# A change to a kernel

A Trainium2 kernel in raw Bass. Each change is traced through the code before it is run; then its result is given, and at the end why.

## The inputs

From the reference program:

~~~python
D_MODEL = 1024
BATCH = 1
SEQ = 512
DEPTH = 2
N_MEM = 256
D_FF = 2816
EPS = 1e-6
ROPE_THETA = 10000.0
GLA_HEADS = 4
GLA_DK = 64
GLA_DV = 128
GLA_RANK = 16
GLA_TAU = 16.0
GLA_CHUNK = 64
GLA_WIDTH = GLA_HEADS * GLA_DV
S5_GROUP = 16
S5_WIDTH = D_MODEL - GLA_WIDTH
S5_GROUPS = S5_WIDTH // S5_GROUP
S5_STATE = 64
S5_DT_MIN = 0.001
S5_DT_MAX = 0.1
ATT_HEADS = 8
ATT_KV_HEADS = 2
ATT_HEAD_DIM = D_MODEL // ATT_HEADS
IDX_HEADS = 8
IDX_DIM = 64
TOPK_MAX = 256
Q_BLOCK = 128
XA_HEADS = 4
XA_HEAD_DIM = D_MODEL // XA_HEADS
N_EVEN = (DEPTH + 1) // 2
N_ODD = DEPTH // 2
EV_SIZES = (GLA_HEADS * GLA_DK, GLA_HEADS * GLA_DK, GLA_WIDTH, GLA_WIDTH, GLA_RANK, S5_WIDTH)
OD_SIZES = (ATT_HEADS * ATT_HEAD_DIM, ATT_KV_HEADS * ATT_HEAD_DIM, ATT_KV_HEADS * ATT_HEAD_DIM,
            IDX_HEADS * IDX_DIM, IDX_DIM, IDX_HEADS)
EV_IN = sum(EV_SIZES)
OD_IN = sum(OD_SIZES)
kernel_name = "hybrid_gla_s5_dsa_macaron_memxattn"
~~~

The reference program's inputs, by name, type and shape:

~~~text
x: float32 [1, 512, 1024]
mem: float32 [1, 256, 1024]
positions: int32 [1, 512]
ffn1_norm: float32 [2, 1024]
ffn1_w_gate: float32 [2, 1024, 2816]
ffn1_w_up: float32 [2, 1024, 2816]
ffn1_w_down: float32 [2, 2816, 1024]
mix_norm: float32 [2, 1024]
ev_w_in: float32 [1, 1024, 2064]
ev_w_out: float32 [1, 1024, 1024]
gla_w_alpha: float32 [1, 16, 256]
gla_b_alpha: float32 [1, 256]
gla_norm: float32 [1, 128]
s5_lambda_re: float32 [1, 32, 64]
s5_lambda_im: float32 [1, 32, 64]
s5_log_dt: float32 [1, 32]
s5_B_re: float32 [1, 32, 64, 16]
s5_B_im: float32 [1, 32, 64, 16]
s5_C_re: float32 [1, 32, 16, 64]
s5_C_im: float32 [1, 32, 16, 64]
s5_D: float32 [1, 32, 16]
s5_w_glu: float32 [1, 512, 512]
s5_b_glu: float32 [1, 512]
od_w_in: float32 [1, 1024, 2120]
od_w_out: float32 [1, 1024, 1024]
xa_norm: float32 [2, 1024]
mem_norm: float32 [1024]
xa_wq: float32 [2, 1024, 1024]
xa_wk: float32 [2, 1024, 1024]
xa_wv: float32 [2, 1024, 1024]
xa_wo: float32 [2, 1024, 1024]
ffn2_norm: float32 [2, 1024]
ffn2_w_gate: float32 [2, 1024, 2816]
ffn2_w_up: float32 [2, 1024, 2816]
ffn2_w_down: float32 [2, 2816, 1024]
final_norm: float32 [1024]
~~~

## The kernel

This version passes the check below. Parts that the changes do not touch are left out, as marked.

~~~python
from contextlib import ExitStack
import numpy as np
import concourse.bass as bass
from concourse import mybir
F32 = mybir.dt.float32
F32R = mybir.dt.float32r
I32 = mybir.dt.int32
ALU = mybir.AluOpType
ACT = mybir.ActivationFunctionType
AX = mybir.AxisListType
P = 128
T = 512
D = 1024
KC = D // P
MEM = 256
FF = 2816
FC = FF // P
# ... lines 18 to 42 left out
FFN_AT = [0, 125, 191, 315]
# ... lines 44 to 66 left out
BANKS = [2, 4, 3, 5]
DOWN_BANKS = [0, 2, 4, 3, 5, 6, 7, 1]
DOWN_FIRST = [5, 6, 7, 0, 1, 2, 3, 4]
# ... lines 70 to 76 stand in the diff
EV_V_BANKS = [2, 3, 0, 4]
GO_BANKS = [2, 4, 6, 7]
def kv_bank(l, t):
# ... lines 80 to 92 left out
NORM_TO = [0, 1, 1, 1, 0, 1, 1, 1]
FFN_NORM = [0, 3, 4, 7]
CONSTANTS_AT, TABLES_AT = [2, 3, 4, 5, 6, 7], 5
OUT_NORM = [2, 3, 6, 7]
SEVEN = {0: 10, 1: 3, 2: 4, 3: 3}
# ... lines 98 to 101 left out
SECOND_BANK = 1
SCRATCH_BANK, TURN_BANK = 0, 1
FIRST_T, SECOND_T = 264, 248
LEAD = FIRST_T - SECOND_T
# ... lines 106 to 116 left out
LOGITS = [(qb, hd + e) for qb, hd in ((3, 0), (2, 0), (3, 2), (2, 2), (3, 4), (2, 4), (3, 6), (2, 6),
                                      (1, 0), (1, 2), (1, 4), (1, 6)) for e in range(2)]
LOGIT_TILES = range(3, 9)
# ... lines 120 to 127 left out
V_BALPHA = 81
V_D = 83
V_BGLU = 87
# ... lines 131 to 151 left out
A_SC = A_ODV + 2 * T
# ... lines 153 to 173 left out
def build_trunk(nc, xT, memT, pos, vecs, w_alpha, s5b, s5bt, s5c, blocks, mats, mask, rows, stream, out):
    with ExitStack() as ctx:
# ... lines 176 to 178 left out
        def S(name):
            if name not in sems:
                sems[name] = ctx.enter_context(nc.semaphore(name))
            return sems[name]
        ps = ctx.enter_context(nc.psum_tensor("ps", [P, 8, T], F32))
        h = sb("h", [P, KC, T])
        X = [sb(f"x{i}", [P, KC, 2, T], F32R) for i in range(2)]
        WU = sb("w_split", [P, 14, HALF], F32R)
        W = WU[:, 0:8, :].rearrange("p (s q h) n -> p s q (h n)", s=2, q=2)
# ... lines 188 to 190 left out
        tg = sb("tg", [P, 2, T])
        tu = sb("tu", [P, 2, T])
        sg = sb("sg", [P, 2, T])
        sq_all = sb("sq", [P, 2 * T + LEAD])
        sq = sq_all[:, 0:2 * T].rearrange("p (q t) -> p q t", q=2)
        rstd = sb("rstd", [P, T])
        std = sb("std", [P, T])
# ... lines 198 to 200 left out
        ones = sb("ones", [P, P])
        ones_r = sb("ones_r", [P, P], F32R)
        sc5 = sb("sc5", [P, 48])
        powers = sb("powers", [P, 14, 16])
        tiny = sb("tiny", [P, 4, 16])
        col = sb("col", [P, 64])
        epsc = sb("epsc", [P, 2])
        t3 = sb("t3", [P, HALF])
        s5_tables = nc.dram_tensor("s5_tables", (4, P, 2 * T), F32, kind="Internal").ap()
        ident = mat[:, 0, :]
# ... lines 211 to 219 left out
        def area(at, n=T):
# ... lines 221 to 235 left out
        def split_p(hd, mc, part):
            return X[hd // 2][:, 4 + 2 * (hd % 2) + mc, part, :]
# ... lines 238 to 243 stand in the diff
            return vec[:, V_GAIN + 8 * n + k:V_GAIN + 8 * n + k + 1]
        def quarter(half, q):
            return slice(half * HALF + q * HALF // 2, half * HALF + (q + 1) * HALF // 2)
        split_ready = S("split_ready")
# ... lines 248 to 265 left out
        second = ps[:, SECOND_BANK, 0:FIRST_T]
# ... lines 267 to 278 left out
        def _(sp):
            def load(b, s, half):
                c = slice(half * HALF, (half + 1) * HALF)
                src = stream[b] if isinstance(b, int) else stream[bass.ds(b, 1)].rearrange("a p n -> p (a n)")
                sp.dma_start(raw[:, s, c], src[:, c]).then_inc(S(f"raw{s}{'ab'[half]}"), 16)
            def reload(b, s, half):
                sp.wait_ge(split_ready if half else S("half_split"), b - 1)
                load(b, s, half)
            def piece(b, half, q):
                c = quarter(half, q)
                sp.dma_start(raw[:, b, c], stream[b][:, c]).then_inc(
                    S(f"raw{b}{'ab'[half]}") if q else S(f"piece{b}{'ab'[half]}"), 16)
            def tokens(at, n):
                sp.dma_start(h[:, at:at + n, :], xT[:, at:at + n, :]).then_inc(S(f"x_in{at}"), 16)
# ... lines 293 to 312 left out
            def seven(f, p):
                g, u, n = FFN_AT[f] + 2 * p, FFN_AT[f] + 2 * p + 1, 3 * (seven_of(f, p) - 1)
                again = p > SEVEN[f]
                sp.wait_ge(S("half_split"), g - 1)
                if again:
                    sp.wait_ge(S("w_sum"), n + 1)
                load(g, g % 2, 0)
                sp.wait_ge(S("half_split"), u - 1)
                load(u, u % 2, 0)
                if again:
                    sp.wait_ge(split_ready, g - 1)
                    sp.wait_ge(S("w_sum"), n + 2)
                else:
                    sp.wait_ge(split_ready, u - 1)
                load(u, u % 2, 1)
                sp.wait_ge(split_ready, u - 1 if again else g - 1)
                if again:
                    sp.wait_ge(S("w_sum"), n + 3)
                load(g, g % 2, 1)
            first = 2
            for f in sorted(SEVEN):
                plain(first, FFN_AT[f] + 2 * SEVEN[f])
                for p in range(SEVEN[f], FC + 1):
# ... lines 336 to 344 stand in the diff
                s, c = b % 2, slice(half * HALF, (half + 1) * HALF)
                pool.wait_ge(S(f"raw{s}{'ab'[half]}"), 16 * (b // 2 + 1))
                if b >= 2:
                    pool.wait_ge(S("block_done") if half else S("half_done"), b - 1)
                if b not in HIGH_ON_ACT:
                    pool.tensor_scalar(W[:, s, 0, c], raw[:, s, c], 1.0, 0.0, ALU.mult, ALU.add
# ... lines 351 to 355 left out
                lo, hi, x = W[:, s, 1, c], W[:, s, 0, c], raw[:, s, c]
                if b == EV_AT + 4:
                    lo, hi, x = (by_rank(a)[:, :, i * RANK:(i + 1) * RANK] for a, i in ((hi, 1), (hi, 0), (x, 0)))
                pool.tensor_tensor(lo, x, hi.bitcast(F32), ALU.subtract
                                   ).then_inc(split_ready if half else S("half_split"), 1)
            def by_rank(x):
                return x.rearrange("p (k j) -> p k j", j=P)
            def split_piece(b, half, q):
# ... lines 364 to 373 left out
                pool.tensor_tensor(W[:, b, 1, c], raw[:, b, c], W[:, b, 0, c].bitcast(F32), ALU.subtract
                                   ).then_inc((split_ready if half else S("half_split")) if q else S("quarter"), 1)
# ... lines 376 to 379 left out
            def seven_prepare(f, p):
# ... lines 381 to 391 left out
                pool.tensor_tensor(t3[:], raw_of(f, "B22"), raw_of(f, "B12"), ALU.subtract).then_inc(S("w_sum3"), 1)
# ... lines 393 to 395 left out
            def seven_product(f, p):
                pool.wait_ge(S("silu"), FC * f + p + 1)
                pool.wait_ge(S("up_ready"), FC * f + p + 1)
                pool.tensor_tensor(hid[:, p, :], sg[:, p % 2, :], tu[:, p % 2, :], ALU.mult).then_inc(S("hid_done"), 1)
            b = 2
            while b < N_BLOCKS:
# ... lines 402 to 409 left out
                n = 2 if b in PAIRS else 1
                for half in range(2):
# ... lines 412 to 426 stand in the diff
                           X[x][:, k, 0, :], X[x][:, k, 1, :], start, stop)
            def mean_square(n):
                pe.wait_ge(*((S("ones_set"), 1) if n == 0 else (S("std_ready"), n)))
                def turn_over(count):
                    for _ in range(count):
                        pe.matmul(ps[:, 2, 0:P], ones[:], ones[:], start=True, stop=True)
                if n == 0:
                    pe.wait_ge(S("sq_added"), 8)
# ... lines 435 to 466 stand in the diff
                if free is not None:
                    pe.wait_ge(*free)
                for k in range(KC):
                    if k == KC // 2:
                        m.then_inc(S("half_done"), 1)
                        pe.wait_ge(split_ready, b + 1)
                    if beside is not None:
                        beside(k)
                    m = tile_k(bank, slot, x, k, k == 0, k == KC - 1)
                m.then_inc(S("block_done"), 1)
            def project(n, at, nt, x, free_sem, free_base, per, waits0, waits1, between=None, beside=None):
# ... lines 478 to 481 left out
                for k in range(KC):
                    if k == KC // 2 and n:
                        pe.wait_ge(split_ready, at + 2)
# ... lines 485 to 498 left out
                    for t in range(min(2, nt)):
                        if n == 0 and k % 4 == 2:
                            pe.wait_ge(split_ready if k == 6 else S("half_split"), t + 1)
# ... lines 502 to 519 left out
                full, first = (nt - 4) // 4, 1
# ... lines 521 to 525 left out
                if between is not None:
# ... lines 527 to 531 left out
                    first = 2
# ... lines 533 to 540 left out
            def ffn(f):
                n, at = FFN_NORM[f], FFN_AT[f]
                x, xo = NORM_TO[n], 1 - NORM_TO[n]
                w0 = [(S("h_ready"), 8 * (n - 1) + (3 if f == 2 else 6))] if n else []
                w1 = [(S("h_ready"), 8 * n)] if n else []
# ... lines 546 to 550 left out
                dn = at + 2 * FC
                order = DOWN_FIRST_SEVEN if f in SEVEN else DOWN_FIRST
                def down_k(slot, d4, b, nn, start, stop):
                    at = order.index(nn) if start else nn
# ... lines 555 to 561 stand in the diff
                    for i, nn in enumerate(order if first else range(8)):
                        if i == 4:
                            m.then_inc(S("half_done"), 1)
                            pe.wait_ge(split_ready, b + 1)
                        if first and nn == 0:
                            pe.wait_ge(S("std_ready"), n + 1)
                        if first and nn == 1 and f not in SEVEN:
                            pe.wait_ge(S("hid_done"), FC * (f + 1))
                        if first and nn == 1 and f in SEVEN:
                            pe.wait_ge(S("gate_ready"), FC * (f + 1) - 1)
                        if first and nn == 7 and f in SEVEN:
                            pe.wait_ge(S("gate_ready"), FC * (f + 1))
                        m = down_k(slot, d4, b, nn, first, False)
                    m.then_inc(S("block_done"), 1)
                lo0 = X_LO_HID[f]
                for d in range(4):
                    down(dn + d, (dn + d) % 2, d, lo0 + d + 1, d == 0)
                with pe.Fori(1, 5) as i:
                    for s in range(4):
# ... lines 581 to 586 stand in the diff
                    m = down_k((dn + 20) % 2, 0, 0, nn, False, False)
                    if nn in (3, 4):
                        m.then_inc(S("half_done"), 1)
                    if nn == 7:
                        m.then_inc(S("block_done"), 1)
                    m = down_k((dn + 21) % 2, 1, 0, nn, False, True)
                    m.then_inc(S("down_out") if nn < 7 else S("block_done"), 1)
            def seven(f, p):
                x, at = NORM_TO[FFN_NORM[f]], FFN_AT[f] + 2 * p
                q, n = seven_of(f, p), 4 * seven_at(f)
                c11, c21, c12, _ = gate_up(p)
                first = p == SEVEN[f]
                def tokens(i, j):
                    t = slice(0, FIRST_T) if i == 1 else slice(FIRST_T, T)
                    return lambda k, part: X[x][:, 4 * (j - 1) + k, part, t]
                def summed(name):
                    return lambda k, part: held_chunk(f, name, part, k)
                def product(dst, name, moving, start=False, stop=False):
                    for k in range(4):
                        c = slice(k * P, (k + 1) * P)
                        wh, wl = (unit(f, name, part)[:, c] for part in range(2))
# ... lines 608 to 624 left out
                pe.wait_ge(split_ready, at + 1)
# ... lines 626 to 634 left out
                pe.wait_ge(split_ready, at + 2)
                if not first:
                    pe.wait_ge(S("m_joined"), 3 * q)
                product(second, "B21", tokens(1, 2), start=True, stop=True).then_inc(S("half_done"), 1)
# ... lines 639 to 641 left out
            def out_proj(o, chunks, lo, n_prev_free, beside=None):
# ... lines 643 to 645 left out
                for t in range(8):
# ... lines 647 to 650 left out
                    if t >= 4:
                        pe.wait_ge(S("h_ready"), 8 * (n - 1) + t - 3)
                    for k in range(KC):
                        if k == KC // 2:
                            m.then_inc(S("half_done"), 1)
                            pe.wait_ge(split_ready, b + 1)
# ... lines 657 to 669 left out
            def kv_tile(l, t, beside=None):
# ... lines 671 to 677 left out
                if t < 8:
                    for k in range(KC):
                        if k == KC // 2:
                            m.then_inc(S("half_done"), 1)
                            pe.wait_ge(split_ready, b + 1)
# ... lines 683 to 687 left out
                else:
                    q = t % 2
                    for kk in range(4):
                        if kk == 2:
                            m.then_inc(S("half_done"), 1)
                            pe.wait_ge(split_ready, b + 1)
# ... lines 694 to 863 left out
            def s5_outputs(q):
# ... lines 865 to 869 left out
                for r in (3, 0, 1, 2):
                    for c in range(2):
                        for jj in range(4):
# ... lines 873 to 876 left out
                            if r == 3:
                                m = pe.matmul(out_r[:, at:at + NK], w, x, start=False, stop=False,
                                              skip_group_check=True)
# ... lines 880 to 917 left out
            def logit_pair(j):
                qb, first = LOGITS[2 * j]
# ... lines 920 to 1061 left out
            def rank_tile():
# ... lines 1063 to 1065 left out
                for k in range(KC):
                    if k == KC // 2:
                        m.then_inc(S("half_done"), 1)
                        pe.wait_ge(split_ready, b + 1)
# ... lines 1070 to 1114 left out
            cross(0, 2, [(S("h_ready"), 14)], [(S("h_ready"), 16)])
# ... lines 1116 to 1120 left out
            def od_fill(n):
                for _ in range(n):
                    if kv_at[0] < 16:
                        kv_tile(1, kv_at[0])
                        kv_at[0] += 1
            attention(od_fill)
            out_proj(2, [(0, k) for k in range(4)] + [(1, k) for k in range(4, 8)], [X_LO_ATT + 7] * 4 + [X_LO_ATT + 8] * 4, [(S("att_s"), 8)])
# ... lines 1128 to 1135 stand in the diff
            def chain(ins, wait=True):
                step[0] += 1
                ins.then_inc(S("act_step"), 1)
                if wait:
                    act.wait_ge(S("act_step"), step[0])
            def hi(dst, src, count, **kw):
                act.activation(dst, src, ACT.Copy, **kw).then_inc(S("x_hi"), 1)
            def token_operands(n, k):
                if k < 4:
                    act.activation(gained[:, k, :], h[:, k, :], ACT.Copy, scale=gain(n, k)).then_inc(S("gained"), 1)
                else:
                    act.activation(gained[:, k, 0:FIRST_T], h[:, k, 0:FIRST_T], ACT.Copy, scale=gain(n, k)
                                   ).then_inc(S("gained"), 1)
                for c in {4: [] if n == 4 else [4], 5: [4, 5] if n == 4 else [5]}.get(k, [k] if k > 5 else []):
                    act.activation(token_sum[:, c - 4, :], h[:, c, FIRST_T:T], ACT.Copy, scale=gain(n, c)
                                   ).then_inc(S("gained"), 1)
            def norm(n, between=None):
                to = NORM_TO[n] if n < 8 else None
                if n == 0:
                    act.wait_ge(S("ones_set"), 1)
                    act.activation(col[:, 0:1], ones[:, 0:1], ACT.Square)
                    act.wait_ge(S("vec_in"), 16)
                    for k in range(KC):
                        if k in X_PIECES:
                            act.wait_ge(S(f"x_in{k}"), 16)
                        hi(X[to][:, k, 0, :], h[:, k, :], 0, scale=gain(0, k))
                        if k < 4:
# ... lines 1163 to 1165 left out
                            act.activation(W[:, 1, 0, c], raw[:, 1, c], ACT.Copy).then_inc(S("piece_high"), 1)
                    for k in range(KC):
                        act.activation(area(k * T) if k else ps[:, SSQ_BANK, :], h[:, k, :], ACT.Square
# ... lines 1169 to 1176 stand in the diff
                    act.wait_ge(S("h_ready"), 8 * (n - 1) + k + 1)
                    if to is not None:
                        if n in (1, 4, 5) and k >= 4:
                            f = {1: 0, 4: 1, 5: 2}[n]
                            act.wait_ge(S("block_done"), FFN_AT[f] + FFN_BLOCKS - (2 if k < 6 else 0))
                        if n in (2, 6) and k >= 4:
# ... lines 1183 to 1194 stand in the diff
                if n == 0:
                    act.wait_ge(S("eps_set"), 2)
                if 0 < n < 8:
                    act.wait_ge(S("sq_added"), 8 * n + 8)
# ... lines 1199 to 1216 stand in the diff
                    act.dma_start(area(A_MEM, 4 * T).rearrange("p (k m) -> p k m", m=MEM), memT
                                  ).then_inc(S("mem_in0"), 16)
# ... lines 1219 to 1224 stand in the diff
                    act.wait_ge(S("gate_ready"), i * 2 + (FC * f + s + 1))
                    act.activation(sg[:, s, :], tg[:, s, :], ACT.Silu).then_inc(S("silu"), 1)
                def table(q):
# ... lines 1228 to 1233 left out
                    chain(act.activation(sn, m, ACT.Sin, scale=TWO_PI_BELOW))
                    chain(act.activation(m, m, ACT.Abs))
                    chain(act.activation(c, m, ACT.Sin, scale=-TWO_PI_BELOW, bias=epsc[:, 1:2]))
# ... lines 1237 to 1242 left out
                dn = at + 2 * FC
                def part(d, d4, used):
                    if used is not None:
                        act.wait_ge(S("block_done"), used)
                    ch = [6, 7, 4, 5][d4]
                    act.activation(X[xo][:, ch:ch + 1, 0, :], hid[:, d, :], ACT.Copy).then_inc(S("x_hi"), 1)
# ... lines 1249 to 1282 left out
            def sums_high(f, names):
                for name in names:
                    i = 4 * seven_at(f) + ["S1", "S2", "S4", "S3"].index(name)
                    act.wait_ge(S("s_sum"), i + 1)
                    if name in ("S4", "S3"):
                        act.wait_ge(S("ssq_done"), FFN_NORM[f] + 1)
                    act.activation(held(f, name, 0), token_sum, ACT.Copy
                                   ).then_inc(S("s_hi"), 1)
            def seven(f, silu, table):
# ... lines 1292 to 1301 left out
                def high(p, name):
# ... lines 1303 to 1318 left out
                    act.activation(unit(f, name, 0), src, ACT.Copy).then_inc(S("u_hi"), 1)
# ... lines 1320 to 1396 left out
            def gla_log():
# ... lines 1398 to 1400 left out
                for p in range(2):
                    m = act.activation(g[:, p * T:(p + 1) * T], ps[:, 6 + p, :], ACT.Abs,
                                       bias=vec[:, V_BALPHA + p:V_BALPHA + p + 1])
# ... lines 1404 to 1421 left out
            def gla():
                def kv(t):
                    kv_out(0, t)
                def square(hd):
                    act.wait_ge(S("go_mm"), hd + 1)
                    if hd >= 2:
                        act.wait_ge(S("gms_mm"), hd - 1)
                    act.activation(sq[:, hd % 2, :], ps[:, GO_BANKS[hd], :], ACT.Square).then_inc(S("gsq"), 1)
                def root(hd):
                    act.wait_ge(S("gms_mm"), hd + 1)
                    if hd >= 1:
                        act.wait_ge(S("grstd"), hd)
                    act.activation(std[:], ps[:, hd % 2, :], ACT.Sqrt, bias=epsc[:, 0:1], scale=float(KC)
                                   ).then_inc(S("gstd"), 1)
# ... lines 1436 to 1504 left out
            def s5():
# ... lines 1506 to 1520 left out
                for tt in range(4):
                    act.activation(val[:, tt, :], ps[:, EV_V_BANKS[tt], :], ACT.Copy,
                                   scale=col[:, 16 + tt:17 + tt]).then_inc(S("gla_v"), 1)
            def glu():
                for n in range(4):
# ... lines 1526 to 1528 left out
                    act.activation(sg[:, n % 2, :], ps[:, GLU_BANKS[n], :], ACT.Sigmoid,
                                   bias=vec[:, V_BGLU + n:V_BGLU + n + 1]).then_inc(S("glu_sig"), 1)
# ... lines 1531 to 1571 left out
            def attention(fill):
# ... lines 1573 to 1589 left out
                def copy(i, kc):
# ... lines 1591 to 1594 left out
                    act.activation(area(A_PT + kc * T), ps[:, 6 + nt % 2, :], ACT.Copy).then_inc(S("att_t"), 1)
# ... lines 1596 to 1620 left out
            def cross(l):
# ... lines 1622 to 1630 left out
                def copies(hd):
                    for mc in range(2):
                        act.wait_ge(S("xa_tr"), 8 * l + 2 * hd + mc + 1)
                        act.activation(split_p(hd, mc, 0), ps[:, BANKS[2 + mc], :], ACT.Copy).then_inc(S("xa_t"), 1)
                def value(hd):
                    if hd == 2:
                        act.wait_ge(S("block_done"), XQ_AT[l] + 8)
                    act.activation(split_v(hd, 0), value_of(hd), ACT.Copy).then_inc(S("xv_hi"), 1)
# ... lines 1639 to 1678 left out
            norm(2, lambda k: kv_out(0, 9 + k) if k in (2, 4, 6) else None)
            cross(0)
            norm(3)
            act.dma_start(area(A_POS + T).bitcast(I32), pos.to_broadcast([P, T])).then_inc(S("pos_in"), 16)
            ffn(1)
            norm(4)
            ffn(2)
            norm(5)
            odd_inputs()
            kv_next[0] = 0
            attention(lambda n: fill(1, n))
            norm(6)
# ... lines 1691 to 1701 stand in the diff
            def chain(ins):
                step[0] += 1
                ins.then_inc(S("dve_step"), 1)
                dve.wait_ge(S("dve_step"), step[0])
            def lo_of(dst, src, hi_ap, count):
                dve.wait_ge(S("x_hi"), count)
                dve.tensor_tensor(dst, src, hi_ap.bitcast(F32), ALU.subtract).then_inc(S("x_lo"), 1)
            def norm(n, factor, mm_sem, mm_base, banks):
                to = NORM_TO[n] if n < 8 else None
                def lower(k):
# ... lines 1712 to 1714 left out
                    dve.scalar_tensor_tensor(X[to][:, k, 1, :], h[:, k, :], gain(n, k),
                                             X[to][:, k, 0, :].bitcast(F32), ALU.mult, ALU.subtract
                                             ).then_inc(S("x_lo"), 1)
                def add_square(k):
                    dve.wait_ge(S("sq_ready"), 8 * n + k + 1)
                    so_far = ps[:, SSQ_BANK, :]
                    if k == 0:
                        ins = dve.tensor_copy(so_far, sq[:, 0, :])
                    else:
                        if 8 * n + k >= 2:
                            dve.wait_ge(S("sq_added"), 8 * n + k)
                        ins = dve.tensor_tensor(tg[:, 0, :] if n == 0 and k == KC - 1 else so_far, so_far,
                                                area(k * T) if n == 0 else sq[:, k % 2, :], ALU.add)
                    ins.then_inc(S("sq_added"), 2 if 8 * n + k == 1 else 1)
                if n == 0:
                    for k in range(KC):
                        lower(k)
                    dve.wait_ge(S("sq_ready"), 1)
                    for k in range(1, KC):
                        add_square(k)
                else:
                    for k in range(KC):
                        if mm_sem is not None and k < 7:
                            dve.wait_ge(mm_sem, mm_base[0] + k + 1)
                        elif mm_sem is not None:
# ... lines 1740 to 1757 stand in the diff
                            lower(k - 1)
                            add_square(k - 1)
# ... lines 1760 to 1762 left out
                if 0 < n < 8:
                    dve.wait_ge(S("ssq_hi"), n)
                    dve.tensor_tensor(X[1 - to][:, 0, 1, :], ps[:, SSQ_BANK, :], X[1 - to][:, 0, 0, :].bitcast(F32),
                                      ALU.subtract).then_inc(S("ssq_lo"), 1)
# ... lines 1767 to 1775 stand in the diff
                n = seven_at(f)
                i = ["S1", "S2", "S4", "S3"].index(name)
# ... lines 1778 to 1782 left out
                dve.tensor_tensor(token_sum, left, right, ALU.add if name == "S1" else ALU.subtract
# ... lines 1784 to 1790 left out
            def token_low(f, name):
# ... lines 1792 to 1798 left out
                dve.tensor_tensor(held(f, name, 1), token_sum,
                                  held(f, name, 0).bitcast(F32), ALU.subtract).then_inc(S("s_lo"), 1)
            def norm_after_ffn(n, f):
                norm(n, 0.5, S("down_out"), (7 * f, FFN_AT[f] + FFN_BLOCKS), DOWN_BANKS)
            def norm_after_out(n, o):
                norm(n, 1.0, None, (None, o), [BANKS[t % 4] for t in range(8)])
            def ffn(f, beside=None, behind=None):
                at, xo = FFN_AT[f], 1 - NORM_TO[FFN_NORM[f]]
                def gate(i, s):
# ... lines 1808 to 1816 left out
                    dst = hid[:, j:j + 1, :] if isinstance(i, int) else hid[:, bass.ds(j, 1), :]
                    dve.tensor_tensor(dst, sg[:, s:s + 1, :], tu[:, s:s + 1, :], ALU.mult
                                      ).then_inc(S("hid_done"), 1)
                def part(d, d4, count):
                    ch = [6, 7, 4, 5][d4]
                    dve.wait_ge(S("x_hi"), count)
# ... lines 1823 to 2011 left out
            def memory_sum(l):
                so_far, total = (t3[:, 0:MEM], t3[:, MEM:T]) if l else (ps[:, 1, MEM:T], std[:, MEM:T])
# ... lines 2014 to 2400 left out
            def odd_inputs():
# ... lines 2402 to 2404 left out
                for u in range(OD_TILES):
                    first = 4 * (u + 1 - LOGIT_TILES[0])
# ... lines 2407 to 2421 left out
            def attention():
# ... lines 2423 to 2427 left out
                def front(i):
                    g, qb, nk, c, pr = unit(i)
                    bias = area(A_SC + qb * T)[:, 0:nk]
# ... lines 2431 to 2440 left out
                def inverse(i):
                    g, qb, nk, c, pr = unit(i)
                    dve.wait_ge(S("att_e"), 4 * i + 4)
                    dve.reciprocal(col[:, c + 12:c + 16], col[:, c + 8:c + 12]).then_inc(S("att_r"), 1)
# ... lines 2445 to 2464 left out
            def cross(l):
# ... lines 2466 to 2485 left out
                def weights_lower(hd):
                    for mc in range(2):
                        dve.wait_ge(S("xa_t"), 8 * l + 2 * hd + mc + 1)
                        dve.tensor_tensor(split_p(hd, mc, 1), ps[:, BANKS[2 + mc], :], split_p(hd, mc, 0).bitcast(F32),
                                          ALU.subtract).then_inc(S("xa_tl"), 1)
# ... lines 2491 to 2515 left out
                normalise(3)
                lower(1)
# ... lines 2518 to 2523 stand in the diff
            dve.memset(epsc[:, 0:1], EPS).then_inc(S("eps_set"), 1)
            dve.memset(epsc[:, 1:2], float(np.pi / 2)).then_inc(S("eps_set"), 1)
            norm(0, 1.0, None, (0,), None)
            ffn(0, lambda: memory_split(0))
            norm_after_ffn(1, 0)
# ... lines 2529 to 2547 left out
            norm_after_ffn(4, 1)
            ffn(2, lambda: memory(1))
            norm_after_ffn(5, 2)
            odd_inputs()
            attention()
            norm_after_out(6, 2)
# ... lines 2554 to 2564 stand in the diff
def rows_of(w, per):
    k, n = w.shape
    return w.reshape(k // P // per, per, P, n).transpose(0, 2, 1, 3)
# ... lines 2568 to 2581 left out
        add(np.stack([gate, up], axis=1).reshape(2 * FC, P, KC, P))
# ... lines 2583 to 2592 left out
    add(wide(np.concatenate([u, pad(al), q, k, r], axis=1)))
# ... lines 2594 to 2607 left out
        for kk, at in zip(ks, (0, 2 * P + WI, 4 * P + 2 * WI) if b < 2 else (0, HALF)):
            opening[b, :, at:at + 2 * P + WI] = each[kk]
    add(opening)
    add(wide(np.concatenate([ki, ki, qi, q, k], axis=1)))
# ... lines 2612 to 2664 left out
~~~

## The check

Each version is built for the chip and then run in the instruction-level simulator with its race detector on. The run must end, and the outputs must be finite and agree with the reference within bounds. A version can fail by a data race, a semaphore race, a deadlock, NaN or inf, wrong values, a read of memory that it has not written, or a refusal by the build. The simulator fills memory that was never written with NaN and refuses most reads of bytes that still belong to an earlier tile.

## Change 1, to the kernel above

~~~diff
--- before.py
+++ after.py
@@ -70,7 +70,10 @@
 DOWN_FIRST_SEVEN = [5, 6, 0, 1, 2, 7, 3, 4]
 SSQ_BANK = 0
 MEAN_BANK, Y_BANKS = 3, (1, 7)
-Y_POOL = (6, 7)
+Y_POOL = [(4, 5, 6, 7), (6, 7)]
+Y_DVE = [tuple(k for k in range(8) if k not in on_pool) for on_pool in Y_POOL]
+HT = T // 2
+A_DONE, B_DONE = 8 * 8 + 8, 8 * 8 + 15
 RCOL_BANK = [6, 7]
 GLU_BANKS = [0, 1, 0, 1]
 OUT_CHUNKS = [(1, k) for k in range(4, 8)] + [(0, k) for k in range(4)]
@@ -238,6 +241,11 @@
         def split_v(hd, part):
             chunk = X[0][:, 2 + hd, part, :] if hd < 2 else X[1][:, hd - 2, part, :]
             return chunk.rearrange("p (m c d) -> p m c d", m=2, c=2)
+        def token_half(e):
+            return slice(e * HT, (e + 1) * HT)
+        def square_of(e, k):
+            at = (8 * e + k) % 4 * HT
+            return sq_all[:, at:at + HT]
         def value_of(hd):
             return VM[:, :, 2 * hd * P:(2 * hd + 2) * P].rearrange("p m (c d) -> p m c d", c=2)
         def gain(n, k):
@@ -336,9 +344,17 @@
                     seven(f, p)
                 first = FFN_AT[f] + 2 * FC + 2
             plain(first, N_BLOCKS)
-            for i, k in enumerate(Y_POOL):
-                sp.wait_ge(S("y_pool"), i + 1)
-                sp.dma_start(out[:, k, :], h[:, k, :]).then_inc(S("out_done"), 16)
+            first, second = token_half(0), token_half(1)
+            for i in range(2):
+                sp.wait_ge(S("y_ready"), 2 * i + 2)
+                sp.dma_start(out[:, 2 * i:2 * i + 2, first], h[:, 2 * i:2 * i + 2, first]).then_inc(S("out_done"), 16)
+            for i in range(2):
+                k = Y_POOL[0][2 * i]
+                sp.wait_ge(S("y_pool"), 2 * i + 2)
+                sp.dma_start(out[:, k:k + 2, first], h[:, k:k + 2, first]).then_inc(S("out_done"), 16)
+            for i, k in enumerate(Y_POOL[1]):
+                sp.wait_ge(S("y_pool"), len(Y_POOL[0]) + i + 1)
+                sp.dma_start(out[:, k, second], h[:, k, second]).then_inc(S("out_done"), 16)
         @block.gpsimd
         def _(pool):
             def split(b, half):
@@ -412,15 +428,32 @@
                     for e in range(n):
                         split(b + e, half)
                 b += n
-            pool.wait_ge(S("y_rows"), 1)
-            for k in Y_POOL:
-                pool.tensor_tensor(h[:, k, :], h[:, k, :], tu[:, 0, :], ALU.mult).then_inc(S("y_pool"), 1)
+            def square_add(e, k):
+                so_far = tg[:, 0, token_half(e)]
+                pool.wait_ge(S("sq_ready"), 64 + 8 * e + k + 1)
+                if k > 1:
+                    pool.wait_ge(S("sq_added"), 64 + 8 * e + k)
+                pool.tensor_tensor(so_far, square_of(e, 0) if k == 1 else so_far, square_of(e, k), ALU.add
+                                   ).then_inc(S("sq_added"), 2 if k == 1 else 1)
+            for k in range(1, 8):
+                square_add(0, k)
+            for k in range(1, 7):
+                square_add(1, k)
+            pool.wait_ge(S("rstd_ready"), 10)
+            for i, k in enumerate(Y_POOL[0]):
+                pool.wait_ge(S("y_rows"), i + 1)
+                y = h[:, k, token_half(0)]
+                pool.tensor_tensor(y, y, rstd[:, token_half(0)], ALU.mult).then_inc(S("y_pool"), 1)
+            pool.wait_ge(S("y_rows"), len(Y_POOL[0]) + 1)
+            for k in Y_POOL[1]:
+                y = h[:, k, token_half(1)]
+                pool.tensor_tensor(y, y, tu[:, 0, 0:HT], ALU.mult).then_inc(S("y_pool"), 1)
         @block.tensor
         def _(pe):
-            def mm3(dst, wh, wl, xh, xl, start, stop):
-                pe.matmul(dst, wh, xh, start=start, stop=False)
-                pe.matmul(dst, wh, xl, start=False, stop=False)
-                return pe.matmul(dst, wl, xh, start=False, stop=stop)
+            def mm3(dst, wh, wl, xh, xl, start, stop, **kw):
+                pe.matmul(dst, wh, xh, start=start, stop=False, **kw)
+                pe.matmul(dst, wh, xl, start=False, stop=False, **kw)
+                return pe.matmul(dst, wl, xh, start=False, stop=stop, **kw)
             def tile_k(bank, slot, x, k, start, stop):
                 c = slice(k * P, (k + 1) * P)
                 return mm3(ps[:, bank, :], W[:, slot, 0, c], W[:, slot, 1, c],
@@ -435,32 +468,40 @@
                     pe.matmul(ps[:, SSQ_BANK, :], ones[:], tg[:, 0, :], start=True, stop=True
                               ).then_inc(S("ssq_done"), 1)
                     return
-                if n == 8:
-                    pe.wait_ge(S("h_ready"), 8 * 7 + 3)
-                    turn_over(1)
-                    pe.wait_ge(S("sq_ready"), 8 * n + 7)
-                    for tt in range(4):
-                        pe.matmul(ps[:, MEAN_BANK + tt, 0:1], sq[:, 0, tt * P:(tt + 1) * P], ones[:, 0:1],
-                                  start=True, stop=False)
-                    turn_over(2)
-                    for tt in range(4):
-                        pe.wait_ge(S("sq_added"), 8 * n + 7 + tt // 2)
-                        m = pe.matmul(ps[:, MEAN_BANK + tt, 0:1], tg[:, 0, tt * P:(tt + 1) * P], ones[:, 0:1],
-                                      start=False, stop=True)
-                    m.then_inc(S("ssq_done"), 1)
-                    turn_over(2)
-                    pe.wait_ge(S("rstd_ready"), 9)
-                    for bank in Y_BANKS:
-                        for tt in range(4):
-                            m = pe.matmul(ps[:, bank, tt * P:(tt + 1) * P], col[:, tt:tt + 1].to_broadcast([P, P]),
-                                          ident, start=True, stop=True)
-                        m.then_inc(S("rstd_rows"), 1)
-                    return
                 pe.wait_ge(S("ssq_lo"), n)
                 for s in range(2):
                     m = pe.matmul(ps[:, SSQ_BANK, :], ones_r[:], X[1 - NORM_TO[n]][:, 0, s, :],
                                   start=(s == 0), stop=(s == 1))
                 m.then_inc(S("ssq_done"), 1)
+            def closing_mean():
+                pe.wait_ge(S("ssq_lo"), 8)
+                pe.wait_ge(S("h_ready"), 8 * 7 + 1)
+                for s in range(2):
+                    m = pe.matmul(ps[:, SSQ_BANK, 0:HT], ones_r[:], X[1][:, 0, s, 0:HT], start=(s == 0), stop=(s == 1),
+                                  skip_group_check=True)
+                m.then_inc(S("ssq_done"), 1)
+            def closing_columns():
+                def turn_over(count):
+                    for _ in range(count):
+                        pe.matmul(ps[:, 2, 0:P], ones[:], ones[:], start=True, stop=True)
+                pe.wait_ge(S("h_ready"), 8 * 7 + 10)
+                turn_over(3)
+                pe.wait_ge(S("sq_added"), B_DONE)
+                for tt in range(2):
+                    pe.matmul(ps[:, MEAN_BANK + tt, 0:1], tg[:, 0, HT + tt * P:HT + (tt + 1) * P], ones[:, 0:1],
+                              start=True, stop=False)
+                pe.wait_ge(S("sq_ready"), 8 * 8 + 16)
+                for tt in range(2):
+                    m = pe.matmul(ps[:, MEAN_BANK + tt, 0:1], square_of(1, 7)[:, tt * P:(tt + 1) * P], ones[:, 0:1],
+                                  start=False, stop=True)
+                m.then_inc(S("ssq_done"), 1)
+                turn_over(2)
+                pe.wait_ge(S("rstd_ready"), 11)
+                for bank in Y_BANKS:
+                    for tt in range(2):
+                        m = pe.matmul(ps[:, bank, tt * P:(tt + 1) * P], col[:, tt:tt + 1].to_broadcast([P, P]),
+                                      ident, start=True, stop=True)
+                    m.then_inc(S("rstd_rows"), 1)
             def tile(b, t, x, free=None, beside=None):
                 slot, bank = t
                 pe.wait_ge(S("half_split"), b + 1)
@@ -555,7 +596,7 @@
                     c = slice(at * P, (at + 1) * P)
                     ch = [6, 7, 4, 5][d4]
                     return mm3(ps[:, DOWN_BANKS[nn], :], W[:, slot, 0, c], W[:, slot, 1, c],
-                               X[xo][:, ch, 0, :], X[xo][:, ch, 1, :], start, stop)
+                               X[xo][:, ch, 0, :], X[xo][:, ch, 1, :], start, stop, skip_group_check=f == 3)
                 def down(b, slot, d4, lo, first):
                     pe.wait_ge(S("half_split"), b + 1)
                     pe.wait_ge(S("x_lo"), lo)
@@ -581,6 +622,23 @@
                         down(i * 4 + (dn + s), (dn + s) % 2, s, i * 4 + (lo0 + s + 1), False)
                 pe.wait_ge(S("half_split"), dn + FC)
                 pe.wait_ge(S("x_lo"), lo0 + FC)
+                if f == 3:
+                    for e in range(2):
+                        tc = token_half(e)
+                        for nn in range(8):
+                            if (e, nn) == (0, 4):
+                                pe.wait_ge(split_ready, dn + FC)
+                            c = slice(nn * P, (nn + 1) * P)
+                            for d, ch in ((20, 6), (21, 7)):
+                                slot = (dn + d) % 2
+                                wh, wl = W[:, slot, 0, c], W[:, slot, 1, c]
+                                xh, xl = X[xo][:, ch, 0, tc], X[xo][:, ch, 1, tc]
+                                m = mm3(ps[:, DOWN_BANKS[nn], tc], wh, wl, xh, xl, False, d == 21,
+                                        skip_group_check=True)
+                            m.then_inc(S("down_out"), 1)
+                            if (e, nn) == (1, 3):
+                                closing_mean()
+                    return
                 for nn in range(8):
                     if nn == 4:
                         pe.wait_ge(split_ready, dn + FC)
@@ -1128,8 +1186,7 @@
             cross(1, 6, [(S("h_ready"), 46), (S("x_lo"), X_LO_ATT + 8)], [(S("h_ready"), 48)])
             out_proj(3, [(0, k) for k in range(KC)], [X_LO_XA[1] + max(k + 1, 4) for k in range(8)], [])
             ffn(3)
-            pe.wait_ge(S("h_ready"), 8 * 7 + 1)
-            mean_square(8)
+            closing_columns()
         @block.scalar
         def _(act):
             step = [0]
@@ -1169,8 +1226,6 @@
                                        ).then_inc(S("sq_ready"), 1)
                     for k in range(KC):
                         token_operands(0, k)
-                if n == 8:
-                    act.activation(tiny[:, 0, 0:1], epsc[:, 0:1], ACT.Sqrt)
                 for k in range(KC if n else 0):
                     if between is not None:
                         between(k)
@@ -1183,12 +1238,6 @@
                             act.wait_ge(S("half_done") if n == 2 else S("block_done"), out_block(n // 2 - 1, 7) + 1)
                         hi(X[to][:, k, 0, :], h[:, k, :], 0, scale=gain(n, k))
                     act.wait_ge(S("sq_added"), 8 * n + k - 1)
-                    if n == 8 and k == KC - 1:
-                        for e in range(2):
-                            act.wait_ge(S("h_ready"), 8 * (n - 1) + k + 1 + e)
-                            c = slice(e * T // 2, (e + 1) * T // 2)
-                            act.activation(sq[:, k % 2, c], h[:, k, c], ACT.Square).then_inc(S("sq_ready"), 1)
-                        continue
                     act.activation(sq[:, k % 2, :], h[:, k, :], ACT.Square).then_inc(S("sq_ready"), 1)
                     if n in FFN_NORM and FFN_NORM.index(n) in SEVEN:
                         token_operands(n, k)
@@ -1199,18 +1248,9 @@
                     act.activation(X[1 - to][:, 0, 0, :], ps[:, SSQ_BANK, :], ACT.Copy).then_inc(S("ssq_hi"), 1)
                 if n and n in FFN_NORM and FFN_NORM.index(n) in SEVEN:
                     sums_high(FFN_NORM.index(n), ("S1", "S2"))
-                if n == 8:
-                    act.activation(h[:, Y_POOL[0], :], h[:, Y_POOL[0], :], ACT.Copy, scale=gain(8, Y_POOL[0]))
                 act.wait_ge(S("ssq_done"), n + 1)
                 if n >= 1:
                     act.wait_ge(S("rstd_ready"), n)
-                if n == 8:
-                    act.activation(std[:, 0:4], ps[:, MEAN_BANK:MEAN_BANK + 4, 0], ACT.Sqrt, bias=epsc[:, 0:1]
-                                   ).then_inc(S("std_ready"), 1)
-                    act.activation(h[:, Y_POOL[1], :], h[:, Y_POOL[1], :], ACT.Copy, scale=gain(8, Y_POOL[1]))
-                    act.wait_ge(S("rstd_rows"), 2)
-                    act.activation(tu[:, 0, :], ps[:, Y_BANKS[1], :], ACT.Copy).then_inc(S("y_rows"), 1)
-                    return
                 act.activation(std[:], ps[:, SSQ_BANK, :], ACT.Sqrt, bias=epsc[:, 0:1]
                                ).then_inc(S("std_ready"), 1)
                 if n == 0:
@@ -1219,6 +1259,44 @@
                     act.dma_start(area(A_TIME), rows[0:1, :].to_broadcast([P, T])).then_inc(S("time_in"), 16)
                     act.dma_start(mat[:], mats).then_inc(S("mat_in"), 16)
                     act.dma_start(msk[:], mask).then_inc(S("msk_in"), 16)
+            def closing_norm():
+                def square(e, k):
+                    i = 8 * e + k
+                    act.wait_ge(S("h_ready"), 8 * 7 + i + 1)
+                    if i >= 4:
+                        act.wait_ge(S("sq_added"), 8 * 8 + i - 3)
+                    act.activation(square_of(e, k), h[:, k, token_half(e)], ACT.Square).then_inc(S("sq_ready"), 1)
+                def weighted(e, k):
+                    y = h[:, k, token_half(e)]
+                    return act.activation(y, y, ACT.Copy, scale=gain(8, k))
+                act.activation(tiny[:, 0, 0:1], epsc[:, 0:1], ACT.Sqrt)
+                for k in range(KC):
+                    square(0, k)
+                square(1, 0)
+                square(1, 1)
+                act.wait_ge(S("sq_added"), A_DONE)
+                act.activation(X[1][:, 0, 0, 0:HT], tg[:, 0, 0:HT], ACT.Copy).then_inc(S("ssq_hi"), 1)
+                square(1, 2)
+                square(1, 3)
+                weighted(0, Y_POOL[0][0]).then_inc(S("y_rows"), 1)
+                act.wait_ge(S("ssq_done"), 9)
+                act.wait_ge(S("rstd_ready"), 8)
+                act.activation(std[:, 0:HT], ps[:, SSQ_BANK, 0:HT], ACT.Sqrt, bias=epsc[:, 0:1]
+                               ).then_inc(S("std_ready"), 1)
+                square(1, 4)
+                weighted(0, Y_POOL[0][1]).then_inc(S("y_rows"), 1)
+                square(1, 5)
+                weighted(0, Y_POOL[0][2]).then_inc(S("y_rows"), 1)
+                square(1, 6)
+                weighted(0, Y_POOL[0][3]).then_inc(S("y_rows"), 1)
+                square(1, 7)
+                weighted(1, Y_POOL[1][0])
+                act.wait_ge(S("ssq_done"), 10)
+                act.activation(col[:, 8:10], ps[:, MEAN_BANK:MEAN_BANK + 2, 0], ACT.Sqrt, bias=epsc[:, 0:1]
+                               ).then_inc(S("std_ready"), 1)
+                weighted(1, Y_POOL[1][1])
+                act.wait_ge(S("rstd_rows"), 2)
+                act.activation(tu[:, 0, 0:HT], ps[:, Y_BANKS[1], 0:HT], ACT.Copy).then_inc(S("y_rows"), 1)
             def ffn(f, beside=None, behind=None):
                 at, xo = FFN_AT[f], 1 - NORM_TO[FFN_NORM[f]]
                 def silu(i, s):
@@ -1691,11 +1769,11 @@
             cross(1)
             norm(7)
             ffn(3)
-            norm(8)
-            for k in range(KC - len(Y_POOL)):
-                act.wait_ge(S("y_ready"), k + 1)
-                act.dma_start(out[:, k, :], h[:, k, :]).then_inc(S("out_done"), 16)
-            act.wait_ge(S("out_done"), 16 * KC)
+            closing_norm()
+            for i, k in enumerate(Y_DVE[1]):
+                act.wait_ge(S("y_ready"), len(Y_DVE[0]) + i + 1)
+                act.dma_start(out[:, k, token_half(1)], h[:, k, token_half(1)]).then_inc(S("out_done"), 16)
+            act.wait_ge(S("out_done"), 16 * (4 + len(Y_POOL[1]) + len(Y_DVE[1])))
         @block.vector
         def _(dve):
             step = [0]
@@ -1740,18 +1818,6 @@
                             dve.wait_ge(S("block_done"), mm_base[1])
                         else:
                             dve.wait_ge(S("block_done"), out_block(mm_base[1], k) + 1)
-                        if n == 8 and k == KC - 1:
-                            for e in range(2):
-                                c = slice(e * T // 2, (e + 1) * T // 2)
-                                dve.scalar_tensor_tensor(h[:, k, c], ps[:, banks[k], c], factor, h[:, k, c],
-                                                         ALU.mult, ALU.add).then_inc(S("h_ready"), 1)
-                            for e in range(2):
-                                c = slice(e * T // 2, (e + 1) * T // 2)
-                                dve.wait_ge(S("sq_added"), 8 * n + KC - 2)
-                                dve.wait_ge(S("sq_ready"), 8 * n + k + 1 + e)
-                                dve.tensor_tensor(tg[:, 0, c], ps[:, SSQ_BANK, c], sq[:, k % 2, c], ALU.add
-                                                  ).then_inc(S("sq_added"), 1)
-                            continue
                         dve.scalar_tensor_tensor(h[:, k, :], ps[:, banks[k], :], factor, h[:, k, :],
                                                  ALU.mult, ALU.add).then_inc(S("h_ready"), 1)
                         if k >= 1:
@@ -1767,9 +1833,6 @@
                 if n and n in FFN_NORM and FFN_NORM.index(n) in SEVEN:
                     first_sums(FFN_NORM.index(n))
                 dve.wait_ge(S("std_ready"), n + 1)
-                if n == 8:
-                    dve.reciprocal(col[:, 0:4], std[:, 0:4]).then_inc(S("rstd_ready"), 1)
-                    return
                 dve.reciprocal(rstd[:], std[:]).then_inc(S("rstd_ready"), 1)
                 dve.wait_ge(S("rstd_ready"), n + 1)
             def token_add(f, name):
@@ -2518,6 +2581,40 @@
                 weights_lower(3)
                 lower(2)
                 lower(3)
+            def closing_norm():
+                def update(e, k):
+                    c = token_half(e)
+                    dve.wait_ge(S("down_out"), 7 * 3 + 8 * e + k + 1)
+                    dve.scalar_tensor_tensor(h[:, k, c], ps[:, DOWN_BANKS[k], c], 0.5, h[:, k, c],
+                                             ALU.mult, ALU.add).then_inc(S("h_ready"), 1)
+                def root(q):
+                    c = slice(q * P, (q + 1) * P)
+                    dve.wait_ge(S("std_ready"), 9)
+                    dve.reciprocal(rstd[:, c], std[:, c]).then_inc(S("rstd_ready"), 1)
+                def result(e, k, row):
+                    y = h[:, k, token_half(e)]
+                    dve.scalar_tensor_tensor(y, y, gain(8, k), row, ALU.mult, ALU.mult).then_inc(S("y_ready"), 1)
+                for k in range(KC):
+                    update(0, k)
+                for k in range(3):
+                    update(1, k)
+                dve.wait_ge(S("ssq_hi"), 8)
+                dve.tensor_tensor(X[1][:, 0, 1, 0:HT], tg[:, 0, 0:HT], X[1][:, 0, 0, 0:HT].bitcast(F32),
+                                  ALU.subtract).then_inc(S("ssq_lo"), 1)
+                update(1, 3)
+                update(1, 4)
+                root(0)
+                for k in range(5, KC):
+                    update(1, k)
+                root(1)
+                dve.wait_ge(S("rstd_ready"), 10)
+                for k in Y_DVE[0]:
+                    result(0, k, rstd[:, 0:HT])
+                dve.wait_ge(S("std_ready"), 10)
+                dve.reciprocal(col[:, 0:2], col[:, 8:10]).then_inc(S("rstd_ready"), 1)
+                dve.wait_ge(S("rstd_rows"), 1)
+                for k in Y_DVE[1]:
+                    result(1, k, ps[:, Y_BANKS[0], 0:HT])
             dve.memset(ones[:], 1.0 / D).then_inc(S("ones_set"), 1)
             dve.wait_ge(S("ones_set"), 1)
             dve.tensor_copy(ones_r[:], ones[:]).then_inc(S("ones_set"), 1)
@@ -2554,11 +2651,7 @@
             cross(1)
             norm_after_out(7, 3)
             ffn(3)
-            norm_after_ffn(8, 3)
-            dve.wait_ge(S("rstd_rows"), 1)
-            for k in range(KC - len(Y_POOL)):
-                dve.scalar_tensor_tensor(h[:, k, :], h[:, k, :], gain(8, k), ps[:, Y_BANKS[0], :], ALU.mult, ALU.mult
-                                         ).then_inc(S("y_ready"), 1)
+            closing_norm()
 def wide(w):
     k, n = w.shape
     return w.reshape(k // P, P, n // P, P).transpose(2, 1, 0, 3)
~~~

### Trace

1. Hunks in order.
- Constants: `Y_POOL` and `Y_DVE` become pairs, with `HT=256`, `A_DONE=72`, `B_DONE=79`.
- Helpers: `token_half`, and `square_of` (four 256-column slots of `sq_all`).
- SP: output DMAs by token half, on `y_ready` and `y_pool`.
- Pool: square sums into `tg[:,0]` on `sq_ready`/`sq_added`, then products of `h` with `rstd` and `tu`.
- PE: `mm3` keywords; the n == 8 mean is replaced by `closing_mean` (bank 0) and `closing_columns` (banks 2, 3, 4, 1, 7); the last two down blocks of `ffn(3)` are cut by token half.
- ACT: `closing_norm` and new output DMAs.
- DVE: `closing_norm` with `update`, `root`, `result`.

2. Constants and names. `Y_DVE` is [(0,1,2,3),(0,1,2,3,4,5)]. In the SP function `first, second = token_half(0), token_half(1)` makes both names local. `plain(first, N_BLOCKS)` has already used `first`, and no printed SP function uses the PSUM view `second`. No name breaks in the printed lines.

3. Does the last down stage compute the same sum? dn = 315+44 = 359. d=20 uses slot 379%2=1 and chunk 6; d=21 uses slot 0 and chunk 7, as `down_k` did. `c` is nn*P and the banks are `DOWN_BANKS[nn]`. All matmuls there have start False. The starts came in `down(..., d == 0)` over the full 512 columns, so the bits are set in both halves and each half accumulates. `split_ready >= dn + FC` stands before nn=4, the first use of the second weight half. Every `f == 3` down matmul carries `skip_group_check`. The sums agree.

4. The new return drops `half_done` and `block_done` for blocks 379 and 380. Does anything still wait for them? Pool splits block 380 after `b-1` = 379, which blocks 0 to 378 supply. The old norm's wait on `block_done`, through `mm_base[1]`, goes with `norm_after_ffn(8, 3)`. No printed wait is stranded.

5. `down_out`. Three earlier FFNs give 7 each, 21. The new loop adds 16, up to 37. `update(e,k)` waits for `7 * 3 + 8 * e + k + 1`: 22 first, 30 for (1,0), 37 last. PE order is e then nn, and the DVE calls run (0,0..7), (1,0..7) in that same order. `h_ready` begins at 56, and `square` waits for 57+i, met by the matching update.

6. Square slots. `sq_added` begins at 64. Pool's (0,1) gives 66, (0,7) gives 72; (1,1) gives 74, (1,6) gives 79. These equal `A_DONE` and `B_DONE`. Waits inside: (0,2) for 66, (1,2) for 74, (1,6) for 78, each the exact count after the previous sum. Each RAW on `so_far` is therefore semaphore-guarded, as the Trainium skill requires across Pool's cores.
Slot reuse: i=4 replaces i=0, wait 65, met by the jump to 66, whose add read slots 0 and 1. i=8 replaces i=4, wait 69, exactly after (0,4). i=12 replaces i=8, wait 73, met by 74. i=15 replaces i=11, wait 76, after (1,3). No slot is overwritten early.

7. Can `A_DONE` be met by (1,1) before (0,7)? Both are Pool instructions in sequence, and the Trainium skill's GPSIMD page says each core finishes its share of N before starting N+1 and completion needs all eight cores. So (0,7) completes no later. Count 72 means the first half is summed.

8. Prior owners of `tg` and `sq`. Pool's first `tg` write waits for `sq_ready` 66. ACT gives that after its `ffn(3)` SiLU reads, on its strict FIFO queue. The norm 7 readers of `sq` are closed by ACT's wait `8 * n + 8` = 64. Half 1 of `tg` is disjoint from half 0, which ACT and DVE are still reading.

9. Is `X[1]` free for the high and low parts of the mean? `ffn(3)` takes x=`X[1]`, xo=`X[0]`; the remaining down matmuls read only `X[0]` chunks 6 and 7. ACT writes after h_ready 66, which follows PE's completed down outputs and so all gate matmuls. `ssq_hi` and `ssq_lo` go from 7 to 8. `closing_mean` reads 256 written columns of each part after `ssq_lo` 8.

10. Bank 0 in `closing_mean`. start=True clears the whole bank's bits and rewrites columns 0 to 255. Is column 256 onward still wanted? (1,0) finished accumulating earlier in PE order. Its reader `update(1,0)` precedes the DVE instruction that increments `ssq_lo`. `update(0,0)` precedes it too. The bank is idle, so the restart is safe.

11. PSUM banks between halves. PE's (1,k) writes columns 256 to 511 of a bank whose columns 0 to 255 `update(0,k)` reads; PE has no wait on `h_ready` before e=1. Can they meet? The bytes differ, so this is only a bank matter. Between the end of (0,k) and the start of (1,k) PE runs seven outputs of six 256-column matmuls: 42 x 109 ns, about 4.6 µs warm. A 256-column PSUM read on DVE costs about (120+256)/0.96 = 392 ns, below the 0.65 µs per PE output, so DVE does not fall behind. At (1,0) DVE is near bank 1 (k=7) while PE is in bank 0. The later delay for `ssq_hi` concerns second-half reads, with no later down accumulation in their banks. By timing no overlap appears; by semaphore alone it is not excluded. This stays as the residual doubt.

12. Other closing banks. `turn_over` writes bank 2 after h_ready 66, which is `update(1,1)`, bank 2's last reader. Banks 3 and 4 wait for `B_DONE`, implying h_ready 71, past k=2 and k=3. Banks 1 and 7 wait for rstd_ready 11, after sq_ready 80 and hence `update(1,7)`. ACT reads bank 0 while PE works in 5, 6, 7 and 1. Each closes.

13. Cycle check. PE stops after (1,3), having already given down_out 33, for `ssq_lo`. DVE needs only (1,2), 32, before it, plus `ssq_hi`, for which ACT needs h_ready 66 and Pool's 72. Then PE gives ssq_done 9; ACT reaches it after square(1,3), which needs h_ready 68 from `update(1,3)`. `root(0)` waits std_ready 9, which ACT gives before square(1,4). square(1,5) needs `update(1,5)`, after `root(0)`. PE needs sq_added 79 and sq_ready 80, ACT then std_ready 10, DVE rstd_ready 11, PE the rows. There is no loop.

14. Results. `root` covers columns 0 to 255 of `rstd`, all written in `std`; counts 9 and 10, then 11 for `col[:,0:2]`. The two rows cover tokens 256 to 511 at columns 0 to 255. DVE does k 0 to 3 and 0 to 5; ACT and Pool do k 4 to 7 and 6, 7, each multiplied once by gain and once by the root. DVE's in-place writes follow the squares, behind std_ready 9 or 10. Pool's y_rows 5 comes after both uncounted `weighted(1,...)` on the same FIFO engine. Pool touches no PSUM; each DVE operation has at most one PSUM input.

15. Output counts. SP: `y_ready` 2 and 4, `y_pool` 2, 4, 5, 6, six DMAs covering k 0-7 first half and 6, 7 second. ACT: y_ready 5 to 10, six DMAs for 0 to 5. Sum 12, equal to 4+2+6, so `out_done` reaches 192.

16. Weighing. Counts, coverage and ordering all agree, with no cycle and no stranded wait. The riskiest new access is the half-bank accumulation beside DVE's read in step 11: bytes are disjoint and the 42 intervening matmuls keep the banks apart. The bank-0 restart is closed by `pe.wait_ge(S("ssq_lo"), 8)`. The forecast is a pass, with a bank conflict the main alternative.

Verdict before the run: it passes the check (chance of passing: 77 in 100).

### Result

The version failed with a data race.

~~~text
PsumBankConflict: PSUM bank conflict (core 0): PE WRITE(ps) and the earlier DVE READ(ps) both use PSUM bank 0, partitions 0-31, and nothing orders them: the earlier instruction is DVE instruction #1878 and engine PE is only synchronized with DVE instructions through #1877.
Prior Instruction I-25704 : DVE TensorScalarPtr wait:S[down_out]>=22 out=[dt.float32@h_set:[[4096, 128], [1, 256]]] in=[dt.float32@ps_set:[[4096, 128], [1, 256]], 0.5, dt.float32@h_set:[[4096, 128], [1, 256]]] op0=AluOpType.mult reverse0=False op1=AluOpType.add reverse1=False apply_transpose=False is_tensor_scalar_addr=False is_scalar_tensor_tensor=True is_tensor_tensor_scan=False negate_second_output=False  update:S[h_ready]++1
Current Instruction I-17549 :  PE Matmult out=[dt.float32@ps_set+256:[[4096, 128], [1, 256]]] in=[dt.float32r@x0_set+6400:[[8192, 128], [1, 256]], dt.float32r@w_split_set+2048:[[7168, 128], [1, 128]]] start_tensor_calc=False stop_tensor_calc=False tile_size=(128, 128) tile_position=(0, 0) 
~~~

## Trying a fix

Step 11 found this hazard, then excused it by timing: PE's `(1,0)` write of bank 0 from column 256 is unordered with `update(0,0)`, DVE #1878; PE is synchronized through #1877. Each second-half output needs its bank's `h_ready` count, 57 to 64, before its first matmul.

~~~diff
--- before.py
+++ after.py
@@ -627,4 +627,6 @@
                         tc = token_half(e)
                         for nn in range(8):
+                            if e:
+                                pe.wait_ge(S("h_ready"), 8 * 7 + nn + 1)
                             if (e, nn) == (0, 4):
                                 pe.wait_ge(split_ready, dn + FC)
~~~

`update(0,nn)` brings `h_ready` to 57 + nn, so each of the eight banks is read before PE writes its second half. Those updates need only first-half `down_out` counts, 22 to 29, all given before `e` becomes 1, so no cycle arises. The remaining risk is a second fault behind the first, in the closing sums or in left-out users of `sq` or `tg`; the printed counts agree, so a pass is likelier. Chance of passing: 84 in 100.

The patched version passed the check.

The run confirms that the wait before each second-half output ends the conflict and that no other fault stops the patched version in the check; it was not run on a chip. The patch cures the fault. PE may no longer enter a bank's second half ahead of DVE's read of its first; the split by token half stays. Only the waits for `nn` 0 to 3, counts 57 to 60, add order. `closing_mean` stands after `(1,3)`, and its wait for `ssq_lo` at 8 already follows all eight `update(0,k)`, so the waits for 61 to 64 were not needed, though the try asked for them.

## Why change 1 failed

The deciding rule is PSUM order by bank, not by bytes: the Trainium skill's PSUM page says to guard by bank × quadrant, and the check applies that rule.

Before the change, the last two down blocks were summed for a bank over all 512 columns before its one `down_out` increment, or the final `block_done`, released it. Within those blocks PE therefore did not return to a bank that DVE had begun to read.

Harm on a chip is unclear. If the two accesses meet, the chip raises `PSUM_COLLISION` and the read mostly returns wrong data. Whether they meet was not measured, and no wait in the failed version keeps them apart for `nn` 0 to 3.

The trace in hindsight. Step 11 reached the exact pair and went wrong. It noted "PE has no wait on `h_ready` before e=1", then rested on "By timing no overlap appears" and left the missing semaphore as "the residual doubt". It took an estimated gap for order, and let disjoint bytes soften a bank rule. The check listed data races, and the printed loop and `update` showed the missing edge.

An estimate of durations does not make PE wait when DVE is late.

Step 16's "Counts, coverage and ordering all agree" is therefore false as to ordering, and its claim that the 42 matmuls "keep the banks apart" rests on the same estimate. Step 3 proved accumulation, not safety. Step 10's order through `ssq_lo` stands by DVE's queue order, and the patched version passed with that part of the code unchanged.

To carry over. When a change splits an accumulation so that PE returns to a PSUM bank, in the same 32-partition quadrant, after another engine was released to read it, find the semaphore wait, direct or through a chain, that covers that read before the second write. Disjoint columns and an estimated time gap are not order.
